# A change to a kernel

A Trainium2 kernel in Tile. Each change is traced through the code before it is run; then its result is given, and at the end why.

## The inputs

From the reference program:

~~~python
D_MODEL = 1024
BATCH = 1
SEQ = 1024
DEPTH = 1
M_HEADS = 4
M_HEAD_DIM = 128
M_WIDTH = M_HEADS * M_HEAD_DIM
M_CHUNK = 128
CONV_WIDTH = 4
N_HEADS = 8
N_KV_GROUPS = 2
N_REP = N_HEADS // N_KV_GROUPS
N_HEAD_DIM = 64
N_WIDTH = N_HEADS * N_HEAD_DIM
N_KV_WIDTH = N_KV_GROUPS * N_HEAD_DIM
CMP_BLOCK = 32
CMP_STRIDE = 16
CMP_HIDDEN = 2 * N_HEAD_DIM
SEL_BLOCK = 64
SEL_TOPK = 16
WINDOW = 512
NSA_Q_BLOCK = 64
REL_BUCKETS = 32
REL_MAX_DIST = 1024
N_BRANCH = 2
BRANCH_WIDTH = 512
D_FF = -(-8 * D_MODEL // (3 * 256)) * 256
RMS_EPS = 1e-6
BIG = 1e9
IN_SIZES = (M_WIDTH, M_WIDTH, M_WIDTH, M_WIDTH, M_HEADS, M_HEADS,
            N_WIDTH, 6 * N_KV_WIDTH, 3 * N_HEADS, N_BRANCH * D_MODEL)
D_IN_TOTAL = sum(IN_SIZES)
kernel_name = 'hybrid_mlstm_nsa_block'
_drawn_inputs = setup_inputs
def setup_inputs(seed: int = 0) -> dict:
    key = jax.random.key(seed)
    ks = jax.random.split(key, 20)
    nrm = lambda k, shape, scale: jax.random.normal(k, shape, jnp.float32) * scale
    x = nrm(ks[0], (BATCH, SEQ, D_MODEL), 1.0)
    g_norm_mix = 1.0 + nrm(ks[1], (DEPTH, D_MODEL), 0.02)
    w_in = nrm(ks[2], (DEPTH, D_MODEL, D_IN_TOTAL), D_MODEL ** -0.5)
    b_in = nrm(ks[3], (DEPTH, D_IN_TOTAL), 0.02)
    b_fgate = jnp.linspace(3.0, 6.0, M_HEADS, dtype=jnp.float32)[None, :] + nrm(ks[4], (DEPTH, M_HEADS), 0.1)
    conv_qk = nrm(ks[5], (DEPTH, CONV_WIDTH, 2 * M_WIDTH), CONV_WIDTH ** -0.5)
    g_mlstm_head = 1.0 + nrm(ks[6], (DEPTH, M_WIDTH), 0.02)
    pe_cmp = nrm(ks[7], (DEPTH, 2, CMP_BLOCK, N_HEAD_DIM), 0.1)
    w_cmp1 = nrm(ks[8], (DEPTH, 2, CMP_BLOCK * N_HEAD_DIM, CMP_HIDDEN), (CMP_BLOCK * N_HEAD_DIM) ** -0.5)
    w_cmp2 = nrm(ks[9], (DEPTH, 2, CMP_HIDDEN, N_HEAD_DIM), CMP_HIDDEN ** -0.5)
    rel_bias = nrm(ks[10], (REL_BUCKETS, N_HEADS), 0.5)
    w_branch = nrm(ks[11], (DEPTH, N_BRANCH, BRANCH_WIDTH, D_MODEL), BRANCH_WIDTH ** -0.5)
    w_out = nrm(ks[12], (DEPTH, D_MODEL, D_MODEL), D_MODEL ** -0.5)
    g_norm_ffn = 1.0 + nrm(ks[13], (DEPTH, D_MODEL), 0.02)
    w_gate = nrm(ks[14], (DEPTH, D_MODEL, D_FF), D_MODEL ** -0.5)
    w_up = nrm(ks[15], (DEPTH, D_MODEL, D_FF), D_MODEL ** -0.5)
    w_down = nrm(ks[16], (DEPTH, D_FF, D_MODEL), D_FF ** -0.5)
    g_final = 1.0 + nrm(ks[17], (D_MODEL,), 0.02)
    return {'x': x, 'g_norm_mix': g_norm_mix, 'w_in': w_in, 'b_in': b_in, 'b_fgate': b_fgate,
            'conv_qk': conv_qk, 'g_mlstm_head': g_mlstm_head, 'pe_cmp': pe_cmp, 'w_cmp1': w_cmp1,
            'w_cmp2': w_cmp2, 'rel_bias': rel_bias, 'w_branch': w_branch, 'w_out': w_out,
            'g_norm_ffn': g_norm_ffn, 'w_gate': w_gate, 'w_up': w_up, 'w_down': w_down, 'g_final': g_final}
def setup_inputs(seed=0):
    import zlib
    import numpy as np
    out = dict(_drawn_inputs(seed))
    spreads = {}
    factors = {'g_norm_mix': 4.534,
     'g_mlstm_head': 21.504,
     'pe_cmp': 4.225,
     'g_norm_ffn': 3.835,
     'g_final': 8.282,
     'b_in': 3.006}
    for name, (base, spread) in spreads.items():
        noise = np.random.default_rng([zlib.crc32(name.encode()), seed]).standard_normal(out[name].shape)
        drawn = base * np.exp(spread * noise) if base else spread * noise
        out[name] = __import__('jax').numpy.asarray(drawn.astype(out[name].dtype))
    for name, factor in factors.items():
        out[name] = (out[name] * factor).astype(out[name].dtype)
    return out
~~~

## The kernel

This version passes the check below. Parts that the changes do not touch are left out, as marked.

~~~python
from contextlib import ExitStack
import concourse.bass as bass
import concourse.tile as tile
from concourse import mybir
from concourse._compat import with_exitstack
from concourse.masks import make_identity
F32 = mybir.dt.float32
F32R = mybir.dt.float32r
AF = mybir.ActivationFunctionType
ALU = mybir.AluOpType
PSUM = bass.MemoryType.PSUM
P = 128
T = 1024
# ... lines 14 to 23 left out
C_MQ, C_MK, C_MV, C_MO, C_MI, C_MF = 0, 512, 1024, 1536, 2048, 2052
C_NQ, C_KV, C_NG, C_MG = 2056, 2568, 3336, 3360
C_KC, C_VC, C_KS, C_VS, C_KW, C_VW = (C_KV + 128 * j for j in range(6))
R_MQ, R_MO, R_NQ, R_KV, R_MG, R_CV, R_GH, R_PE, N_ROW = 0, 12, 16, 20, 26, 42, 74, 78, 110
# ... lines 28 to 40 left out
class Buf:
    def __init__(self, ap=None, prior=(), make=None):
        self.make = make
        self.ap, self.prior, self.w, self.r, self.over = ap, list(prior), [], [], False
        self.bank = None
class Step:
    def __init__(self, alts, fn, deps, writes, lat, rank, after):
        self.alts, self.fn, self.deps, self.writes = dict(alts), fn, deps, writes
        self.lat, self.rank, self.after, self.end, self.eng = lat, rank, after, None, None
class Plan:
    HOP, LOOK = 190.0, {"PE": 10, "SP": 60, "ACT": 60, "DVE": 60, "Pool": 60}
    def __init__(self, banks, look=None, slack=0.0, **clock):
        self.LOOK, self.slack = look or self.LOOK, slack
        self.clock = dict({"PE": 0.0, "ACT": 0.0, "DVE": 0.0, "Pool": 0.0, "SP": 0.0}, **clock)
        self.todo = {e: [] for e in self.clock}
        self.at, self.n, self.boost = {}, 0, 0
        self.landed = [0.0] * 8
        self.banks = [[ap, None] for ap in banks]
    def buf(self, keys=(), ap=None, prior=(), make=None):
        b = Buf(ap, prior, make)
        for k in keys:
            p = self.at.get(k)
            if p is not None and p not in b.prior:
                b.prior.append(p)
            self.at[k] = b
        return b
    def trail(self, b):
        return set(b.w + b.r) if b.w else set(b.r).union(*(self.trail(p) for p in b.prior))
    def step(self, alts, fn, reads=(), writes=(), lat=0.0, after=0.0, kb=0.0, nd=0):
        deps = {d for b in reads for d in b.w} | {d for b in writes for d in b.w + b.r}
        for b in writes:
            if not b.w:
                for p in b.prior:
                    p.over = True
                    deps |= self.trail(p)
        if any(b.over for b in (*reads, *writes)):
            raise RuntimeError("a region is used after it was given away")
        st = Step(alts, fn, deps, writes, lat, self.n - self.boost, after)
        st.kb, st.nd = kb, nd
# ... lines 80 to 97 left out
    def ready(self, st, eng, free, first):
        t = max(st.after, self.landed[st.nd - 9]) if st.nd else st.after
# ... lines 100 to 104 left out
        for d in st.deps:
            if d.end is None:
                return None
            t = max(t, d.end + d.lat + ((60.0 if eng == "PE" else 105.0) if d.eng == eng else self.HOP + self.slack * (eng == "PE")))
        return t
    def run(self):
        free = self.free_banks()
        while any(self.todo.values()):
# ... lines 113 to 135 left out
            for k in range(st.nd):
                t += st.alts[e] / st.nd
                self.landed.append(max(t + 1500.0, self.landed[-1]) + st.kb / st.nd * 4.1)
# ... lines 139 to 144 left out
def body(ctx, tc, a, out):
# ... lines 146 to 154 left out
    ident = cst[:, 0, :]
# ... lines 156 to 161 left out
    bigp = att_stack.enter_context(tc.tile_pool(name="bigp", bufs=1, side="right"))
# ... lines 163 to 169 left out
    COLS = con.tile([P, N_ROW], F32, name="COLS")
# ... lines 171 to 189 left out
    RND = Region(bigp, "RND", 1032)
    RMV = Region(bigp, "RMV", 1032)
    RSM = Region(bigp, "RSM", 740)
    TR = [Region(tqp, f"T{n}", 4096, F32R if n else F32) for n in range(3)]
# ... lines 194 to 201 left out
    def MVH():
        return by(RMV(), NT)
# ... lines 204 to 230 left out
    d_kc = [tc.dram_tile([P, T], F32, name=f"d_kc{j}") for j in range(2)]
    d_kh = [tc.dram_tile([P, T], F32, name=f"d_kh{j}") for j in range(2)]
    d_kl = [tc.dram_tile([P, T], F32, name=f"d_kl{j}") for j in range(2)]
    d_qh = [tc.dram_tile([P, T], F32, name=f"d_qh{j}") for j in range(4)]
    d_ql = [tc.dram_tile([P, T], F32, name=f"d_ql{j}") for j in range(4)]
    d_y = [tc.dram_tile([P, 4, T], F32, name=f"d_y{e}") for e in range(2)]
    d_ym = [tc.dram_tile([P, T], F32, name=f"d_ym{j}") for j in range(4)]
    d_yn = [tc.dram_tile([P, T], F32, name=f"d_yn{j}") for j in range(4)]
    d_h = [tc.dram_tile([P, D], F32, name=f"d_h{j}") for j in range(NT)]
    d_gu = [tc.dram_tile([P, T], F32, name=f"d_gu{j}") for j in range(NFF)]
    d_mg = [tc.dram_tile([P, T], F32, name=f"d_mg{j}") for j in range(16)]
    class Stream:
# ... lines 243 to 250 left out
        def add(self, src, shape, dst):
            self.jobs.append((src, shape, dst))
            return len(self.jobs) - 1
        def dma(self, upto):
            while self.nd <= min(upto, len(self.jobs) - 1):
                src, (n, m), _ = self.jobs[self.nd]
                t = self.pool.tile([P, T], F32, name=f"raw{self.nd}", tag="raw", bufs=self.bufs)
                v = t[:, 0:n * m].rearrange("p (n m) -> p n m", n=n)
                col = 0
                for s in (src if isinstance(src, list) else [src]):
                    w = s.shape[-1]
                    nc.sync.dma_start(v[:, :, col:col + w], s)
                    col += w
                self.raw[self.nd] = v
                self.base[self.nd] = t
                self.nd += 1
        def split(self, upto, pool=False):
            while self.ns <= min(upto, len(self.jobs) - 1):
# ... lines 269 to 271 left out
                dst = self.jobs[n][2]
                if dst is None:
                    hi, lo = (wpl.tile([P, *self.jobs[n][1]], F32R, name=f"w{e}{n}", tag=f"w{e}", bufs=2) for e in ("hi", "lo"))
                else:
                    hi, lo = dst()
                nc.scalar.activation(hi, v, AF.Copy)
# ... lines 278 to 287 left out
    def split_evict(hi, lo, src):
        nc.scalar.activation(hi, src, AF.Copy)
        nc.vector.tensor_tensor(lo, src, cast32(hi), ALU.subtract)
    def mm3(ps, ah, al, bh, bl, first, last):
        nc.tensor.matmul(ps, ah, bh, start=first, stop=False)
        nc.tensor.matmul(ps, ah, bl, start=False, stop=False)
        nc.tensor.matmul(ps, al, bh, start=False, stop=last)
# ... lines 295 to 315 left out
    def parity(ap, r):
        return ap.rearrange("p (j r c) -> p r j c", r=2, c=P)[:, r]
    FS = {}
    for q, (kh, r) in {1: (0, 0), 2: (1, 0), 3: (1, 1), 4: (0, 1)}.items():
        FS[q] = [t[r][:, 4 * kh:4 * kh + 4].rearrange("p k (j c) -> p k j c", c=P) for t in UT]
    XK = (10, 11, 12, 3)
    XS = [slot(n) for n in XK]
    TA = TR[0]()
    gB, BB, rows = TA[:, 0:1024], TA[:, 1024:1312], TA[:, 1312:1440][0:N_ROW, :]
    VT = [TA[:, 1536 + 256 * z:1792 + 256 * z] for z in range(2)]
    SQ = TA[:, 2048:2560].bitcast(mybir.dt.bfloat16)
    VS = [TR[1](F32R)[:, 512 * z:512 * z + 512].rearrange("p (n d) -> p n d", n=4) for z in range(2)]
    MVS = [RND()[:, 512 * z:512 * z + 512] for z in range(2)]
# ... lines 329 to 344 stand in the diff
    gq.dma_start(rows[20:26, :], rv(bin_[C_KV:C_KV + 768], 6))
    gq.dma_start(rows[26:42, :], rv(bin_[C_MG:C_MG + 2048], 16))
    gq.dma_start(rows[R_CV:R_CV + 32, :], a["conv_qk"].rearrange("j (n c) -> (j n) c", c=P))
    gq.dma_start(rows[R_GH:R_GH + 4, :], rv(a["g_mlstm_head"], 4))
    gq.dma_start(rows[R_PE:R_PE + 32, :], a["pe_cmp"].rearrange("j (o w) d -> (j o) (w d)", w=2))
    gq.dma_start(BF, a["b_fgate"].partition_broadcast(P))
    gq.memset(cast32(KHC), 0.0)
    gq.memset(cast32(KLC), 0.0)
    gq.memset(cast32(VHC), 0.0)
    gq.memset(RELT, 1.0)
    gq.dma_start(RELT[0:32, :], a["rel_bias"])
    PAIRS = [("qk", 0), ("kw", 0), ("qk", 1), ("cv", 0), ("qk", 2), ("mg", 0), ("qk", 3), ("nq", 0),
             ("mg", 2), ("nq", 2), ("o", 0), ("o", 2), ("mg", 4), ("mg", 6), ("mg", 8)]
    DSLOT = [11, 0, 11, 0, 11, 0, 11, 0, 0, 0, 4, 0, 4, 6, 0]
    HSLOT = {1: lambda r: slot(6 + r), 7: lambda r: slot(11 + r), 9: lambda r: (RND, RMV)[r]()[:, 0:1024],
# ... lines 360 to 382 left out
    pl = Plan([psp.tile([P, 512], F32, name=f"bk{n}", tag=f"bk{n}", bufs=1) for n in range(8)],
              {"PE": 160, "SP": 120, "ACT": 260, "DVE": 400, "Pool": 200}, 1000.0, ACT=2300.0, DVE=1000.0, SP=750.0, Pool=14000.0)
# ... lines 385 to 389 left out
    def step1(eng, cost, fn, reads=(), writes=(), **kw):
        return pl.step(((eng, cost),), lambda e: fn(), reads, writes, **kw)
    def ew(alts, out_, x, y, alu, reads, writes, **kw):
        return pl.step(alts, lambda e: ENG[e].tensor_tensor(out_(), x(), y(), alu), reads, writes, **kw)
    def dma(fn, reads=(), writes=(), kb=512.0, nd=1, **kw):
        return pl.step((("SP", 400.0 * nd),), lambda e: fn(), reads, writes, kb=kb, nd=nd, **kw)
# ... lines 396 to 404 left out
        return pl.buf([k for n in ns for k in keys_of(n)], True)
    ub = {}
    for q in (1, 2, 3, 4):
        for j in range(4):
            ub[q, j] = pl.buf([("U", q, j)], True)
    colb, gtb, dmv, dvh = (pl.buf((), True) for _ in range(4))
    bvb = pl.buf(["MVH"], True)
    rb = {"n": 0}
    def ring(fn, kb, nd=1, **kw):
        i = rb["n"]
        rb["n"] += 1
        b = pl.buf([("R", i % 3)], RAWP[i % 3])
        dma(lambda: fn(b.ap), (), [b], kb=kb, nd=nd, **kw)
        return b
    bx, stb = {}, {}
# ... lines 420 to 427 stand in the diff
    vsb = [pl.buf((), True) for z in range(2)]
    dcol = pl.buf((), True)
    def w_p0(z):
        k0, n, c0, w, at = ((0, 8, C_VS, P, 0), (0, 6, C_VW, 152, P), (6, 2, C_VW, 152, P))[z]
        v3 = lambda ap: ap[:, 0:n * w].rearrange("p (k c) -> p k c", k=n)
        b = ring(lambda ap: nc.sync.dma_start(v3(ap), wink[:, k0:k0 + n, c0:c0 + w]), n * w / 2.0)
        hi, lo = P0H[:, k0:k0 + n, at:at + w], P0L[:, k0:k0 + n, at:at + w]
        step1("ACT", n * w * 1.05, lambda: nc.scalar.activation(hi, v3(b.ap), AF.Copy), [b], [p0hb[z]])
# ... lines 436 to 442 stand in the diff
        b = ring(lambda ap: nc.sync.dma_start(by(ap, 2), wink[:, 2 * m:2 * m + 2, C_MV:C_MV + 512]), 512.0)
        hi, lo = MVW[0][m], MVW[1][m]
        step1("ACT", 1000.0, lambda: nc.scalar.activation(hi, by(b.ap, 2), AF.Copy), [b], [mvwb[m]])
        step1("DVE", 1140.0, lambda: nc.vector.tensor_tensor(lo, by(b.ap, 2), cast32(hi), ALU.subtract), [b], [mvwb[m]])
    def norm(i):
        st, x_ = STA[i % 3], XS[i % 4]
        sb = stb[i] = pl.buf([("st", i % 3)], True)
        v = nc.vector
        step1("ACT", 1150.0, lambda: nc.scalar.activation(SQ, x_, AF.Square, accum_out=st[:, 0:1]), bx[i], [sb, sqb])
        step1("DVE", 100.0, lambda: v.tensor_scalar(st[:, 0:1], st[:, 0:1], 1.0 / D, EPS, ALU.mult, ALU.add), (), [sb])
        step1("ACT", 130.0, lambda: nc.scalar.activation(st[:, 1:2], st[:, 0:1], AF.Sqrt), (), [sb])
        step1("DVE", 730.0, lambda: rstd_b(st), (), [sb])
# ... lines 455 to 461 stand in the diff
    def trans(i):
        cs = slice(P * (i // 2), P * (i // 2) + P)
        for z in range(2):
            pt = pl.buf()
            def go(z=z, pt=pt):
                for k in range(4):
                    nc.tensor.transpose(pt.ap[:, P * k:P * k + P], XS[i % 4][:, 512 * z + P * k:512 * z + P * k + P], ident)
            step1("PE", 650.0, go, [bx[i][z]], [pt], after=8000.0)
            hi, lo = (t[i % 2][:, 4 * z:4 * z + 4, cs] for t in UT)
            v = lambda pt=pt: by(pt.ap, 4)
            step1("ACT", 587.0, lambda hi=hi, v=v: nc.scalar.activation(hi, v(), AF.Copy), [pt], utile(i, z))
            step1("DVE", 605.0, lambda hi=hi, lo=lo, v=v: nc.vector.tensor_tensor(lo, v(), cast32(hi), ALU.subtract), [pt], utile(i, z))
    def p0(i):
        ps = pl.buf()
        cs = slice(P * (i // 2), P * (i // 2) + P)
        for z in range(2):
            def go(z=z):
                for k in range(4 * z, 4 * z + 4):
                    mm3(ps.ap[:, 0:288], UT[0][i % 2][:, k, cs], UT[1][i % 2][:, k, cs], P0H[:, k, :], P0L[:, k, :], k == 0, k == KT - 1)
            step1("PE", 12 * 133.0, go, utile(i, z) + p0hb + p0lb, [ps])
        vt, vs = VT[i % 2], VS[i % 2]
        vb, sb = vtb[i % 2], vsb[i % 2]
# ... lines 484 to 497 stand in the diff
            for o_, s_, x_, y_ in ((0, COLS, slice(4, 8), slice(0, 4)), (4, COLS, slice(R_MO + 1, R_MO + 4, 2), slice(R_MO, R_MO + 3, 2)),
                                   (6, COLS, slice(R_KV + 1, R_KV + 2), slice(R_KV, R_KV + 1)),
                                   (7, COLS, slice(R_KV + 4, R_KV + 5), slice(R_KV + 2, R_KV + 3)),
                                   (8, NQB, slice(1, 4, 2), slice(0, 3, 2)),
                                   (10, COLS, slice(R_MG + 1, R_MG + 10, 2), slice(R_MG, R_MG + 9, 2))):
                w_ = s_[:, x_].shape[-1]
                nc.vector.tensor_tensor(DB[:, o_:o_ + w_], s_[:, x_], s_[:, y_], ALU.subtract)
        step1("DVE", 1300.0, go, [pm], [colb])
    mvsb = [pl.buf((), True) for z in range(2)]
    def tail_mv(i):
        ps = pl.buf()
        pl.boost = -100 - 20 * i if i > 3 else 0
        for z in range(2):
            def go(z=z):
                cs = slice(P * (i // 2), P * (i // 2) + P)
                for k in range(4 * z, 4 * z + 4):
# ... lines 514 to 531 stand in the diff
        if i < 4:
            w_mv(i)
    cols()
    for i in range(NT):
# ... lines 536 to 542 stand in the diff
    for j in range(4):
        for z in range(2):
            dma(lambda j=j, z=z: nc.sync.dma_start(d_b12[z][:, :, j], cast32(FS[4][z][:, :, j])), [ub[4, j]], [db12], kb=256.0)
    RB, SB_, OB = {}, {}, {}
    cnt = {"r": 0, "o": 0}
    NPR = len(PAIRS)
    def load_raw(n, z):
        if n >= NPR:
            return
        RB[n, z] = ring(lambda ap: load_pairw(n, z, ap), 512.0, 2 if PAIRS[n][0] in ("qk", "kw") else 1)
    def sums(n, s):
        if (n, s) in SB_:
            return SB_[n, s]
# ... lines 556 to 560 left out
        b.at = lambda: half(s_, z)
# ... lines 562 to 574 left out
    def prep(n, q):
# ... lines 576 to 586 left out
        if PAIRS[n][0] == "nq":
            step1("ACT", 525.0, lambda: nc.scalar.activation(h, src(), AF.Copy, scale=-0.125), [r], [b])
            step1("DVE", 605.0, lambda: nc.vector.scalar_tensor_tensor(l, src(), -0.125, cast32(h), ALU.mult, ALU.subtract), [r, b], [b])
        else:
            step1("ACT", 525.0, lambda: nc.scalar.activation(h, src(), AF.Copy), [r], [b])
# ... lines 592 to 602 left out
    def dests(n):
        if n not in DST:
            s = DSLOT[n]
            olds = {r: [pl.at[k] for k in keys_of(s + r) if k in pl.at] for r in range(2)}
            DST[n] = {(r, c): pl.buf([("S", s + r, c)], True, prior=[b for b in olds[r] if not hasattr(b, "row")])
# ... lines 608 to 612 left out
    def product(n, q):
# ... lines 614 to 616 left out
        ps = pl.buf()
        for z in range(2):
# ... lines 619 to 622 left out
            step1("PE", 6 * 226.7, go, [o] + fb(q), [ps])
# ... lines 624 to 629 left out
    def evict(n, q, ps, b_, db):
# ... lines 631 to 633 left out
            step1("DVE", 605.0, lambda: nc.vector.tensor_tensor(y.at(), p3(), x.at(), ALU.add), [ps, x], [y])
        if q == 1:
            y = d[0, 0]
            step1("ACT", 587.0, lambda: nc.scalar.activation(y.at(), p3(), AF.Identity, bias=b_), [ps, colb], [y])
# ... lines 638 to 643 left out
            step1("DVE", 662.0, lambda: nc.vector.scalar_tensor_tensor(y.at(), p3(), db, x.at(), ALU.add, ALU.add), [ps, x], [y])
# ... lines 645 to 678 left out
    def gates():
        iT, fT, e_, u, ln = (S[2]()[0:32, P * z:P * z + P] for z in range(5))
        r_, zz = (RMV()[0:32, 512 + P * z:512 + P * z + P] for z in range(2))
# ... lines 682 to 689 left out
        g("DVE", 300.0, g1, [gtb])
        pg = pl.buf()
        def g2():
            for z in range(2):
                nc.tensor.transpose(pg.ap[0:32, P * z:P * z + P], GIF[:, z].rearrange("p c h -> p (c h)"), ident)
        g("PE", 220.0, g2, (), [pg])
# ... lines 696 to 705 left out
        g("DVE", 130.0, lambda: v.tensor_scalar(u, e_, 1.0, None, ALU.add))
# ... lines 707 to 722 left out
        def g7():
            nc.tensor.transpose(pr.ap[0:1, 0:32], GPK[:, 0:1], ident[0:32, 0:32])
            nc.tensor.transpose(pr.ap[0:1, 32:64], GPK[:, 1:2], ident[0:32, 0:32])
        g("PE", 200.0, g7, (), [pr])
# ... lines 727 to 733 left out
        g("PE", 150.0, lambda: nc.tensor.transpose(pc.ap[0:32, 0:1], GMP[:, 0:8, :].rearrange("p c h -> p (c h)"), ident[0:1, 0:1]), (), [pc])
# ... lines 735 to 745 left out
        dma(g11, [gscb], [dms], kb=32.0)
        pq = pl.buf()
        def g12():
            nc.tensor.transpose(pq.ap[:, 0:32], iT, ident[0:32, 0:32])
            nc.tensor.transpose(pq.ap[:, 32:64], e_, ident[0:32, 0:32])
        step1("PE", 200.0, g12, [gscb], [pq])
# ... lines 752 to 758 left out
    for t in (1, 2, 3):
        for j in range(4):
            x = pl.buf([("T", t, j)], True)
            tb[t, j] = [pl.buf([("TE", t, j, e)], True, prior=[x] + x.prior) for e in range(2)]
    for j in range(4):
        tb[4, j] = [pl.buf((), True, prior=[ub[4, j]]) for e in range(2)]
# ... lines 765 to 768 left out
    def tsplit(t, j, src, b):
        hb, lb = tb[t, j]
        hi = lambda: (FS[4] if t == 4 else TB(t))[0][:, :, j]
        lo = lambda: (FS[4] if t == 4 else TB(t))[1][:, :, j]
        step1("ACT", 525.0, lambda: nc.scalar.activation(hi(), src(), AF.Copy), [b], [hb])
# ... lines 774 to 795 left out
    pl.boost = 60
    preps(4)
    pl.boost = 0
    mvhb = pl.buf(["MVH"], True, prior=[gmv])
# ... lines 800 to 802 left out
    def rel_rows():
        OH = lambda s: slot(6 + s // 2)[0:33, 480 * (s % 2):480 * (s % 2) + 480]
        ohb = sbuf(6, 7)
        dma(lambda: [nc.sync.dma_start(slot(6 + z)[0:33, 0:960], a["oh"][:, 960 * z:960 * z + 960]) for z in range(2)], (), [ohb], kb=250.0, nd=2)
# ... lines 807 to 810 left out
        pl.step((("PE", 3600.0),), four, [ohb], pbs)
        for s, pb in enumerate(pbs):
# ... lines 813 to 815 left out
            step1("DVE", 560.0, lambda pb=pb, ra=ra: nc.vector.tensor_copy(ra(), pb.ap[0:NH, 0:480]), [pb], [rr])
            dma(lambda ra=ra, sl=sl: nc.sync.dma_start(d_row[:, sl], ra()), [rr], [drow], kb=15.0)
        for h in range(NH):
            dma(lambda h=h: nc.sync.dma_start(d_rep[h], d_row[h, :].partition_broadcast(P)), [drow], [drep], kb=1500.0)
# ... lines 820 to 822 left out
    QK = {}
    def conv(n):
# ... lines 825 to 827 left out
        for r in range(2):
# ... lines 829 to 835 left out
            step1("ACT", 1060.0, lambda acc=acc, x=x, w=w: nc.scalar.activation(acc(), x(), AF.Copy, scale=w(3)), rd, [b])
            for z in range(1, 4):
                step1("DVE", 1200.0, lambda acc=acc, x=x, w=w, z=z: nc.vector.scalar_tensor_tensor(
                    acc()[:, z:T], x()[:, 0:T - z], w(3 - z), acc()[:, z:T], ALU.mult, ALU.add), rd, [b])
# ... lines 840 to 846 left out
        step1("ACT", 4700.0, silu, (), bs + [gtb] * (h == 0))
        if h == 0:
            step1("DVE", 1350.0, lambda: nc.vector.reciprocal(GT[:, :, 0:24], GT[:, :, 0:24]), (), [gtb])
        QK[h] = bs
    def finish(n):
# ... lines 852 to 854 left out
        if nm == "qk":
            pl.boost = -60
            conv(n)
            pl.boost = 0
        elif nm in ("kw", "nq"):
            for r in range(2):
# ... lines 861 to 864 left out
                step1("ACT", 1000.0, lambda hi=hi, v=v: nc.scalar.activation(hi(), v(), AF.Copy), rows_[r], [hb])
# ... lines 866 to 868 left out
        else:
# ... lines 870 to 876 left out
            for r in range(2):
                v = lambda r=r: slot(DSLOT[n] + r)
                if nm == "o":
# ... lines 880 to 882 left out
                    step1("ACT", 1000.0, lambda yv=yv, v=v: nc.scalar.activation(rnd(v()), yv(), AF.Copy), [hb], rows_[r])
# ... lines 884 to 889 left out
    def head(h):
        qb, kb = QK[h]
        q3, k3 = ((lambda r=r: by(slot(4 + 2 * (h % 2) + r), NT)) for r in range(2))
        hm = pl.buf(["MVH"], True) if h else mvhb
        dma(lambda: nc.sync.dma_start(MVH()[:, :, 0:MD], d_mv[:, h]), [dmv], [hm], kb=512.0)
# ... lines 895 to 902 left out
        def masks(cp):
            mbb[cp], sbb[cp] = pl.buf([("MB", cp % 2)], True), pl.buf([("SB", cp % 2)], True)
            r0 = d_MS[h + 8 * cp:h + 8 * cp + 1, :]
            dma(lambda: nc.sync.dma_start(by(half(10, cp % 2), 2), bass.AP(tensor=r0.tensor, offset=r0.offset, ap=[[0, P], [8 * P, 2], [1, 2 * P]])),
                [dms], [mbb[cp], sbb[cp]], kb=512.0)
            pl.step((("DVE", 342.0),), lambda e: ENG[e].tensor_tensor(
                MB(cp), causal[:, None, :].to_broadcast([P, 2, P]), MB(cp), ALU.subtract), (), [mbb[cp]])
            step1("DVE", 190.0, lambda: nc.vector.tensor_copy(dec[:, 2 * cp:2 * cp + 2], SB(cp)[:, :, 127]), [sbb[cp]], [decb[cp]])
            pl.step((("DVE", 342.0),), lambda e: ENG[e].tensor_tensor(
                SB(cp), q3()[:, 2 * cp:2 * cp + 2], SB(cp), ALU.mult), [qb], [sbb[cp]])
        def st_a(c):
            pa_ = pab[c] = pl.buf([("pa", c % 2)])
            def go():
                nc.tensor.matmul(pa_.ap[:, 0:128], k3()[:, c, :], q3()[:, c, :], start=True, stop=True)
                nc.tensor.transpose(pa_.ap[:, 128:256], k3()[:, c, :], ident)
            step1("PE", 340.0, go, [qb, kb], [pa_])
# ... lines 919 to 925 left out
            step1("DVE", 205.0, lambda: nc.vector.tensor_tensor(pt.at(), pa_.ap[:, 0:128], ea(), ALU.mult), [pa_, e_], [pt])
            pl.step((("ACT", 333.0),), lambda e: (
                nc.vector.tensor_scalar(kw.at(), pa_.ap[:, 128:256], ea()[:, 127:128], None, ALU.mult) if e == "DVE" else
                nc.scalar.activation(kw.at(), pa_.ap[:, 128:256], AF.Copy, scale=ea()[:, 127:128])), [pa_, e_], [kw])
        def st_b(c):
            v_ = lambda: MVH()[:, c, :]
            if c < NT - 1:
                pu = pab[c]
                step1("PE", 225.0, lambda: nc.tensor.matmul(pu.ap[:, 256:256 + MD + 1], kwb[c].at(), v_(), start=True, stop=True), [kwb[c], hm], [pu])
                cn = cnb[c] = pl.buf([("CN", c % 3)], CNB[c % 3])
                if c == 0:
                    step1("DVE", 205.0, lambda: nc.vector.tensor_copy(cn.ap, pu.ap[:, 256:256 + MD + 1]), [pu], [cn])
                else:
                    step1("DVE", 258.0, lambda: nc.vector.scalar_tensor_tensor(
                        cn.ap, cnb[c - 1].ap, dec[:, c:c + 1], pu.ap[:, 256:256 + MD + 1], ALU.mult, ALU.add), [pu, cnb[c - 1], decb[c // 2]], [cn])
# ... lines 941 to 945 left out
            step1("PE", 225.0 if c == 0 else 450.0, go, [ptb[c], hm] + ([sbb[c // 2], cnb[c - 1]] if c else []), [pn])
            pl.step((("ACT", 310.0),), lambda e: (
                nc.scalar.activation(ND()[:, c, :], pn.ap[:, 0:MD + 1], AF.Copy) if e == "ACT" else
# ... lines 949 to 984 left out
        for z in range(2):
            py = pl.buf()
            ym, ya = pl.buf([("S", 8, z)], True), lambda z=z: half(8, z)
            def go(z=z, py=py):
                for c in range(4):
                    nc.tensor.transpose(py.ap[:, P * c:P * c + P], hn()[:, 4 * z + c, :], ident)
            step1("PE", 440.0, go, [nd], [py])
            gh = COLS[:, R_GH + h:R_GH + h + 1]
            pl.step((("ACT", 586.0),), lambda e, py=py, ya=ya, gh=gh: (
                nc.scalar.activation(ya(), py.ap, AF.Copy, scale=gh) if e == "ACT" else
                nc.vector.tensor_scalar(ya(), py.ap, gh, None, ALU.mult)), [py], [ym])
            dma(lambda z=z, ya=ya: nc.sync.dma_start(d_ym[h][:, 512 * z:512 * z + 512], ya()), [ym], [dym], kb=256.0)
    FLB = []
    def compress():
# ... lines 999 to 1004 left out
        dma(w2load, (), [w2b], kb=200.0, nd=2)
# ... lines 1006 to 1013 left out
        def load_kx(j):
            kxb[j] = sbuf(10, 11)
            def go():
                src = d_kc[j].rearrange("(g p) t -> p g t", g=2)
                nc.sync.dma_start(KX()[0:64, :, :], src)
                nc.sync.dma_start(KX()[64:128, :, 0:T - 1], src[:, :, 1:T])
            dma(go, [dkc], [kxb[j]], kb=1024.0, nd=2)
# ... lines 1021 to 1024 left out
        def flat(j, o):
            o4 = o // 4
            if o % 4 == 0:
                flb[j, o4] = pl.buf([("fl", o4)], True, prior=[f0] + f0.prior if j == 0 else ())
            pc = R_PE + 16 * j + o
            src = lambda: KX()[:, :, 2 * o:2 * o + 16 * 62 + 1:16]
            dst = lambda: by(fl(o), 2)
            pl.step((("DVE", 238.0), ("ACT", 398.0)), lambda e: (
                nc.vector.tensor_scalar(dst(), src(), COLS[:, pc:pc + 1], None, ALU.add) if e == "DVE" else
                nc.scalar.activation(dst(), src(), AF.Identity, bias=COLS[:, pc:pc + 1])), [kxb[j]], [flb[j, o4]])
        def hidden(j, o4, ph):
# ... lines 1036 to 1038 left out
            step1("PE", 4 * 225.0, go, [flb[j, o4], w1b[j, o4 // 2]], [ph])
# ... lines 1040 to 1044 left out
        for j in range(2):
# ... lines 1046 to 1056 left out
            if j == 0:
                step1("PE", 225.0, lambda po=po: nc.tensor.matmul(po.ap[:, 0:126], w2()[:, 0, :], hs(), start=True, stop=True), [w2b, hsb], [po])
                p3 = lambda po=po: po.ap[:, 0:126].rearrange("p (g c) -> p g c", g=2)
                hi, lo = KHC[:, :, 0:NCMP], KLC[:, :, 0:NCMP]
            else:
# ... lines 1062 to 1064 left out
                step1("PE", 250.0, two, [w2b, hsb], [po])
                p3 = lambda po=po: po.ap[0:NCMP, 0:128].rearrange("p (g d) -> p g d", g=2)
                hi, lo = VHC[0:NCMP, :, 0:64], VHC[0:NCMP, :, 64:128]
            step1("ACT", 300.0, lambda hi=hi, p3=p3: nc.scalar.activation(hi, p3(), AF.Copy), [po], [cmpb])
            step1("DVE", 300.0, lambda hi=hi, lo=lo, p3=p3: nc.vector.tensor_tensor(lo, p3(), cast32(hi), ALU.subtract), [po], [cmpb])
# ... lines 1070 to 1077 left out
    VREG = [(S[3], 8), (RND, 8), (RMV, 8), (RSM, 5), (S2B, 3)]
# ... lines 1079 to 1102 left out
    def load_f(p, r, w, eng):
        h = 2 * p + r
        t_, o_, n_ = (fbt(r), 127, T) if not w else (FWT[r](), FX + 127, 640)
# ... lines 1106 to 1120 left out
    def first_loads():
        gq = nc.gpsimd
        b = {n: sbuf(n) for n in (4, 6, 10, 11, 12)}
        gl(2, lambda: load_q(0, 0, gq), [dqq[0]], [b[4]])
        gl(4, lambda: load_k(0, 1, gq), [dkk], [b[10], b[11], b[12]])
# ... lines 1126 to 1128 left out
        b.update({n: pl.buf(keys_of(n), True, prior=FLB) for n in (8, 9)})
        gl(2, lambda: load_q(0, 1, gq), [dqq[0]], [b[5]])
        dma(lambda: load_f(0, 1, 0, nc.sync), [drep], [b[7]])
        gl(4, lambda: load_k(0, 0, gq), [dkk], [b[8], b[9]])
    FWT = {}
    def last_loads():
        b = sbuf(2)
        FWT[1] = lambda: S[2]()
        dma(lambda: load_f(0, 1, 1, nc.sync), [drep], [b], kb=320.0)
# ... lines 1138 to 1145 left out
    def first_merge():
        n = j_mg[MG0]
        b = pl.buf([("R", 0)], RAWP[0])
        src = ws.jobs[n][0]
        v8 = lambda t: t.rearrange("p (k c) -> p k c", k=KT)
        dma(lambda: nc.sync.dma_start(v8(b.ap), src), (), [b])
        hi, lo = (OPT[z].rearrange("p a (k c) -> p (a k) c", c=P) for z in (1, 2))
        hb, lb = (pl.buf([("O", z, y) for y in range(2)], True) for z in (1, 2))
        step1("ACT", 1000.0, lambda: nc.scalar.activation(hi, v8(b.ap), AF.Copy), [b], [hb])
# ... lines 1155 to 1162 left out
    for n in range(NPR):
        for x in SEQ[n]:
            pl.boost = 80
            preps(next(i for i, y in enumerate(plist) if y not in run) + 4)
            run.add(x)
            pl.boost = 0
# ... lines 1169 to 1185 left out
    with ExitStack() as sc:
# ... lines 1187 to 1256 left out
        def s_job(u, kind, r):
# ... lines 1258 to 1265 left out
            s = psC.tile([P, T], F32, name=f"S{u}{kind}{r}", tag="S", bufs=2)
# ... lines 1267 to 1269 left out
            e = cp.tile([P, T if b == 1 else 640], F32, name=f"E{u}{kind}{r}", tag="E" + kind, bufs=4)
# ... lines 1271 to 1302 left out
        def scale(u, part):
# ... lines 1304 to 1310 left out
            def one(b, r, eng="DVE"):
                n = (ncmp(i), P * (i + 1), P * nwin(i))[b]
                e = EX[u, "c"][:, r, 0:n] if b == 0 else EX[u, "w" if b == 2 else "s", r][:, 0:n]
                if eng == "ACT":
                    nc.scalar.activation(e, e, AF.Copy, scale=RS[u][:, r, b:b + 1])
                else:
                    nc.vector.tensor_scalar(e, e, RS[u][:, r, b:b + 1], None, ALU.mult)
            todo = [(first, None)]
            for b in ((2, 0) if part == 0 else (1,)):
                for r in range(2):
                    todo.append((lambda eng="DVE", b=b, r=r: one(b, r, eng), (u, b) if r == 1 else None))
# ... lines 1322 to 1338 left out
        def t_job(u, gi, grp, last):
# ... lines 1340 to 1344 left out
            pt = psC.tile([P, 2, 2 * P], F32, name=f"T{u}_{gi}", tag="T", bufs=2)
            for z, (b, kb) in enumerate(grp):
                for r in range(2):
                    e = EX[u, "c"][:, r, :] if b == 0 else EX[u, "w" if b == 2 else "s", r][:, P * kb:P * kb + P]
                    nc.tensor.transpose(pt[:, z, P * r:P * r + P], e, ident)
            hl = []
            def high():
                hl.append(cp.tile([P, 2, 2 * P], F32R, name=f"TH{u}_{gi}", tag="TH", bufs=NTH))
                nc.scalar.activation(hl[0][:, 0:m], pt[:, 0:m], AF.Copy)
# ... lines 1354 to 1356 left out
            def pv():
# ... lines 1358 to 1360 left out
                for z, (b, kb) in enumerate(grp):
                    if b == 0:
                        vv = VHC[:, g, :]
                    else:
                        vv = vhl(kb + (max(0, i - 4) if b == 2 else 0), 2 * (b - 1) + g)
# ... lines 1366 to 1368 left out
                if last:
                    os_ = cp.tile([P, 256], F32, name=f"os{u}", tag="os", bufs=2)
                    def out_copy():
                        nc.scalar.activation(os_, po, AF.Copy)
                        dst = d_yn[p].rearrange("(r d) t -> d r t", r=2)[:, :, P * i:P * i + P]
                        half = lambda z: os_[64 * z:64 * z + 64, :].rearrange("d (r t) -> d r t", r=2)
                        nc.sync.dma_start(dst, half(0))
                        while low_half:
                            low_half.pop()()
                        low_half.append(lambda: nc.gpsimd.dma_start(dst, half(1), accum_op=ALU.add))
# ... lines 1379 to 1389 left out
        chain = {"S": [], "T": [], "V": []}
        queues = {"PE": [], "ACT": [], "DVE": []}
        clock = {"PE": 0.0, "ACT": 0.0, "DVE": 0.0}
# ... lines 1393 to 1402 left out
        def build_s(u):
            p, i = units[u]
            ops = {}
            for k, r in (("w", 0), ("w", 1), ("s", 0), ("s", 1)):
# ... lines 1407 to 1418 left out
                if u >= 2:
                    deps.append(("T", u - 2, b))
# ... lines 1421 to 1423 left out
                so = push(Op("PE", cost, deps, emit, (u, 1)))
# ... lines 1425 to 1444 left out
        def build_t(u, ops):
# ... lines 1446 to 1448 left out
            for gi, (part, grp) in enumerate(gr):
# ... lines 1450 to 1455 left out
                deps += chain["T"]
                t = push(Op("PE", 214.0 * m, deps, emit, (u, 0), "T"))
                chain["T"] = [t]
# ... lines 1459 to 1464 left out
                t.extra = ("T", lo)
# ... lines 1466 to 1472 left out
                pv = push(Op("PE", 428.0 * m / 2, dp, emit_pv, (u, 3)))
# ... lines 1474 to 1479 left out
        def dep_op(d):
            if isinstance(d, tuple):
                if d[0] == "T":
# ... lines 1483 to 1514 left out
        def place_dense(t):
            ev, evict = next(cd)
            dn["mid"] = evict is None
            end = clock["PE"] = t + 3 * MM
# ... lines 1519 to 1522 left out
            if evict is not None:
                e = dn["next"][0]
                pe = Op("PE", 3 * MM, [], None, (-1, 0))
# ... lines 1526 to 1534 left out
        LOOK = {"PE": 24, "ACT": 24, "DVE": 40}
        while any(queues.values()):
            best = None
            for e in queues:
# ... lines 1539 to 1549 left out
                if e == "PE" and not dn["done"] and dense_at() is not None:
                    dst = max(clock["PE"], dense_at())
                    if cand is None or cand[2] > dst + 120.0:
                        cand = ((dst, (999, 0)), None, dst)
# ... lines 1554 to 1602 left out
    def own(key, pool, shape, dt, tag):
        if key not in held or held[key].dtype != dt:
            held[key] = pool.tile([P, *shape], dt, name=f"{tag}_{len(held)}_{dt.name}", tag=tag, bufs=1)
# ... lines 1606 to 1632 left out
        return pl.buf(keys_of(n), make=lambda: slot_ap(n, dt))
    def piece(c):
        n, z = divmod(c, 2)
        return pl.buf(half_keys(n, z), make=lambda: slot_ap(n, F32)[:, z, :])
# ... lines 1637 to 1639 left out
        return pl.buf(half_keys(n, z), make=lambda: f32(n)[:, z, :])
    def ukeys(e, ks, rs, js):
        return [("U", e, k, r, j) for k in ks for r in rs for j in js]
    pl = Plan([PS[:, n, :] for n in range(8)], {"PE": 60, "SP": 60, "ACT": 100, "DVE": 140, "Pool": 60}, 1000.0)
# ... lines 1644 to 1652 left out
    def split_steps(hi, lo, src, reads, writes, lo_alts=V, hi_cost=525.0):
        act(hi_cost, hi, src, AF.Copy, reads, writes)
        ew(lo_alts, lo, src, lambda: cast32(hi()), ALU.subtract, reads + writes, writes)
    def dma(dst, src, reads=(), writes=(), kb=256.0, **kw):
        pl.step((("SP", 400.0),), lambda e: nc.sync.dma_start(dst(), src()), reads, writes, kb=kb, nd=1, **kw)
    def dma_add(dst, src, writes, lat, reads=(), kb=256.0, after=0.0):
        pl.step((("Pool", 1000.0),), lambda e: nc.gpsimd.dma_start(dst(), src(), accum_op=ALU.add), reads, writes, lat=lat, kb=kb, nd=1, after=after)
# ... lines 1660 to 1666 left out
    vb = pl.buf(ukeys("L", range(8), range(2), range(4)), True)
# ... lines 1668 to 1670 left out
    def weights(t):
        hb, lb = pl.buf(keys_of(31 + t % 2), True), pl.buf(keys_of(33 + t % 2), True)
        if t > 1:
            raw = 28 + t - 2
            rb = pl.buf(keys_of(raw), True)
            if t > 2:
                dma(lambda: wv(f32(raw)), lambda: wbr[:, 4:8, 2 * P * (t - 1):2 * P * t], (), [rb], kb=512.0, after=6500.0)
            act(1000.0, lambda: wat(t, 0, F32R), lambda: f32(raw), AF.Copy, [rb], [hb])
# ... lines 1679 to 1689 left out
    def yload(k, h):
# ... lines 1691 to 1693 left out
        else:
            dma(lambda: y.ap, lambda: d_yn[k - 4][:, 512:1024], (), [y], after=5500.0 if k == 7 else 0.0)
        hb, lb = pl.buf(half_keys(k, h), True), pl.buf(half_keys(8 + k, h), True)
        act(525.0, lambda: slot_ap(k, F32R)[:, h, :], lambda: y.ap, AF.Copy, [y], [hb])
        ew(V, lambda: slot_ap(8 + k, F32R)[:, h, :], lambda: y.ap, lambda: cast32(slot_ap(k, F32R))[:, h, :], ALU.subtract, [y, hb], [lb])
        yb[k, h] = [hb, lb]
    def branch0(d, h):
        ps = pl.buf()
# ... lines 1702 to 1704 left out
        pl.step((("PE", 12 * 226.7),), go, wb[0] + [vb], [ps])
        ew(V, lambda: mixed(d, h), lambda: ps.ap, lambda: mixed(d, h), ALU.mult, [ps], [mxb[d, r, h] for r in range(2)])
    def branch1(t, h):
        for d in (2 * t - 2, 2 * t - 1):
            hs = slice(512 * h, 512 * h + 512)
            g, ps = gpiece(), pl.buf()
            dma(lambda g=g: g.ap, lambda d=d: d_mg[8 + d][:, hs], (), [g], after=6500.0 if t > 2 or h else 0.0)
# ... lines 1712 to 1715 left out
            pl.step((("PE", 12 * 226.7),), go, wb[t] + [x for k in range(4, 8) for x in yb[k, h]], [ps])
# ... lines 1717 to 1725 left out
    def wo_load(n, kh, ch):
        b = wo_tile(n)
        dma(lambda: b.ap, lambda: wo_blk(kh, ch), (), [b], kb=1024.0, after=6500.0)
    def wo_add(n, kh, ch):
        b = WT[n]
        dma_add(lambda: b.ap, lambda: wo_blk(kh, ch), [b], 12000.0, kb=1024.0)
# ... lines 1732 to 1748 left out
    def prepare(q, w, kk, src, reads):
# ... lines 1750 to 1753 left out
        act(525.0, lambda: f(ap(0)), src, AF.Copy, reads, [hb])
# ... lines 1755 to 1767 left out
        pl.step((("DVE", 670.0),), lambda e: nc.vector.scalar_tensor_tensor(out_(), x(), -1.0, y(), ALU.mult, ALU.subtract), reads, writes)
# ... lines 1769 to 1780 left out
    def wprod(q, j, ps, first=True, last=True):
# ... lines 1782 to 1786 left out
        pl.step((("PE", 12 * 226.7),), go, [x for w in "AB" for kk in range(4) for x in opb[q, w, kk][:2]], [ps])
# ... lines 1788 to 1798 left out
        src = a["x"][P * i:P * i + P, 512 * c:512 * c + 512]
        dma_add(lambda: b.ap, lambda: src, [b], 8500.0, reads)
    def post(r, c, j, ps, of=None, form=1):
# ... lines 1802 to 1813 left out
    def rstd_steps(*rows):
        at = lambda c: sml[:, rows[0]:rows[-1] + 1:2, c:c + 1] if len(rows) > 1 else sml[:, rows[0], c:c + 1]
        w = [stb[i] for i in rows]
# ... lines 1817 to 1828 left out
    def stt(out_, x, i, g, reads, writes, two=False):
        if two:
            pl.step((("ACT", 520.0),), lambda e: nc.scalar.activation(out_(), x(), AF.Copy, scale=sml[:, i, 4:5]),
# ... lines 1832 to 1834 left out
        pl.step((("DVE", 670.0),), lambda e: nc.vector.scalar_tensor_tensor(out_(), x(), sml[:, i, 4:5], g(), ALU.mult, ALU.mult),
                [stb[i]] + reads, writes)
# ... lines 1837 to 1852 left out
        src = d_h[i][:, 512 * c:512 * c + 512]
# ... lines 1854 to 1912 left out
        src = a["w_up" if m % 2 else "w_gate"].rearrange("(k p) c -> p k c", p=P)
# ... lines 1914 to 1954 left out
            pl.step((("DVE", 670.0),), lambda e: nc.vector.scalar_tensor_tensor(b.ap, b.ap, -1.0, g.ap, ALU.mult, ALU.mult), [g], [b])
# ... lines 1956 to 1961 left out
        ps = pl.buf()
# ... lines 1963 to 2114 left out
    pl.boost = 80
# ... lines 2116 to 2123 left out
    pl.boost = 0
# ... lines 2125 to 2147 left out
    def load(src, reads=()):
# ... lines 2149 to 2163 left out
    def more(b, src, reads=()):
# ... lines 2165 to 2173 left out
        ps = [pl.buf() for _ in range(4)]
# ... lines 2175 to 2213 left out
            pl.step((("DVE", 400.0),), lambda e: nc.vector.tensor_scalar(o[1].ap, o[1].ap, c(4), None, ALU.mult), w, [o[1]])
# ... lines 2215 to 2227 left out
    at = lambda b: (lambda: b.ap)
# ... lines 2229 to 2232 left out
    ps = product(a1, xx)
# ... lines 2234 to 2242 left out
    ps = product(a3, yy)
# ... lines 2244 to 2251 left out
    ps = product(a1, xx)
# ... lines 2253 to 2257 left out
    ps = product(a3, xx)
# ... lines 2259 to 2265 left out
    ps = product(a4, xx)
# ... lines 2267 to 2279 left out
    ps = product(a2, zz)
# ... lines 2281 to 2290 left out
    ps = [pl.buf() for _ in J]
# ... lines 2292 to 2323 left out
    for off, dist, hi in ((0, d1, 1024), (FX, d2, 512)):
# ... lines 2325 to 2336 left out
    data = {k: np.ascontiguousarray(np.asarray(inputs[k]).reshape(s)) for k, s in _SHAPES.items()}
# ... lines 2338 to 2346 left out
~~~

## The check

Each version is built for the chip and then run in the instruction-level simulator with its race detector on. The run must end, and the outputs must be finite and agree with the reference within bounds. A version can fail by a data race, a semaphore race, a deadlock, NaN or inf, wrong values, a read of memory that it has not written, or a refusal by the build. The simulator fills memory that was never written with NaN and refuses most reads of bytes that still belong to an earlier tile. Tile gives a tile its slot at its first write; tiles of one tag take their slots in the order in which the code first writes them, while other ready work may be reordered; a deadlock over slots is found when the kernel is built. The race detector takes semaphore waits and drains, with what follows from them, as order. Queue order serves between TensorE's matmuls and transposes, except in the row-tile case below; on another engine it does not order a compute instruction's write after an earlier compute instruction's read, whatever the distance. It also counts as data races, when nothing orders them, two engines on one PSUM bank and 32-partition quadrant, reads included; two matmuls from different row tiles of one tiling mode into one bank and quadrant; and two Pool instructions in which different Q7 cores both read or both write the same 16 partitions, the cores being counted from each operand's start partition. A wait on an engine's compute instruction covers its earlier compute instructions. Most reads of SBUF or PSUM bytes last written under another tensor's name are refused, padding included.

## Change 1, to the kernel above

~~~diff
--- before.py
+++ after.py
@@ -329,16 +329,20 @@
     BV = RMV()[:, 0:512]
     MIR = GIF.rearrange("p z c h -> p (z c h)").rearrange("p (k c) -> p k c", k=KT)
     RAWP = [wpl.tile([P, T], F32, name=f"rp{z}", tag="raw", bufs=3) for z in range(3)]
+    ONE, GROW = TA[0:1, 3872:4000], TA[0:1, 2560:3872]
+    VROW = RMV()[0:1, 512:1024]
+    one = lambda v: v.rearrange("(n c) -> n c", n=1)
+    nc.vector.memset(ONE, 1.0)
+    nc.scalar.dma_start(GROW[:, 0:1024], one(a["g_norm_mix"]))
     nc.scalar.dma_start(cst, a["cst"].rearrange("p (n c) -> p n c", n=2))
-    nc.scalar.dma_start(gB, a["g_norm_mix"].partition_broadcast(P))
     nc.scalar.activation(warm, eps, AF.Sqrt)
     bin_ = a["b_in"]
     gq = nc.gpsimd
     gq.dma_start(MIR, wink[:, :, C_MI:C_MI + 8])
-    gq.dma_start(BB[:, 0:128], bin_[C_VS:C_VS + P].partition_broadcast(P))
-    gq.dma_start(BB[:, 128:280], bin_[C_VW:C_VW + 152].partition_broadcast(P))
-    gq.dma_start(BB[:, 280:288], bin_[C_MI:C_MI + 8].partition_broadcast(P))
-    gq.dma_start(BV, bin_[C_MV:C_MV + 512].partition_broadcast(P))
+    gq.dma_start(GROW[:, 1024:1152], one(bin_[C_VS:C_VS + P]))
+    gq.dma_start(GROW[:, 1152:1304], one(bin_[C_VW:C_VW + 152]))
+    gq.dma_start(GROW[:, 1304:1312], one(bin_[C_MI:C_MI + 8]))
+    gq.dma_start(VROW, one(bin_[C_MV:C_MV + 512]))
     rv = lambda v, n: v.rearrange("(n c) -> n c", c=P)
     gq.dma_start(rows[0:16, :], rv(bin_[0:2048], 16))
     gq.dma_start(rows[16:20, :], rv(bin_[C_NQ:C_NQ + 512], 4))
@@ -420,8 +424,12 @@
     def xb(i):
         n = XK[i % 4]
         bx[i] = [pl.buf([("MB", z), ("SB", z)] if n == 10 else [("S", n, z)], True) for z in range(2)]
-        dma(lambda: nc.sync.dma_start(XS[i % 4], a["x"][P * i:P * i + P, :]), (), bx[i], kb=1152.0 if i == 1 else 512.0)
-    sqb, gbb = pl.buf((), True), pl.buf((), True)
+        dma(lambda: nc.sync.dma_start(XS[i % 4], a["x"][P * i:P * i + P, :]), (), bx[i], kb=512.0)
+    sqb, gbb, bbb = pl.buf((), True), [pl.buf((), True) for z in range(2)], pl.buf((), True)
+    def spread(dst, src, b, after):
+        ps, n = pl.buf(), dst.shape[-1]
+        step1("PE", 1.77 * n, lambda: nc.tensor.matmul(ps.ap[:, 0:n], ONE, src, start=True, stop=True), (), [ps], after=after)
+        step1("DVE", 80.0 + 1.05 * n, lambda: nc.vector.tensor_copy(dst, ps.ap[:, 0:n]), [ps], [b])
     vtb = [pl.buf((), True) for z in range(2)]
     p0hb = [pl.buf([("T", 3, j) for j in range(4)] if z == 0 else (), True) for z in range(4)]
     p0lb = [pl.buf((), True) for z in range(4)]
@@ -436,7 +444,7 @@
         step1("DVE", n * w * 1.12, lambda: nc.vector.tensor_tensor(lo, v3(b.ap), cast32(hi), ALU.subtract), [b, p0hb[z]], [p0lb[z]])
     def w_mi():
         hi, lo = P0H[:, :, 280:288], P0L[:, :, 280:288]
-        step1("ACT", 200.0, lambda: nc.scalar.activation(hi, MIR, AF.Copy), (), p0hb[3:], after=7000.0)
+        step1("ACT", 200.0, lambda: nc.scalar.activation(hi, MIR, AF.Copy), (), p0hb[3:], after=8500.0)
         step1("DVE", 180.0, lambda: nc.vector.tensor_tensor(lo, MIR, cast32(hi), ALU.subtract), p0hb[3:], p0lb[3:])
     mvwb = [sbuf((4, 5, 6, 7)[m], (8, 9, 0, 1)[m]) for m in range(4)]
     def w_mv(m):
@@ -455,7 +463,7 @@
         for z in range(2):
             ds_ = slice(512 * z, 512 * z + 512)
             step1("DVE", 605.0, lambda ds_=ds_: v.scalar_tensor_tensor(x_[:, ds_], x_[:, ds_], st[:, 2:3], gB[:, ds_], ALU.mult, ALU.mult),
-                  [sb, gbb], [bx[i][z]], after=7500.0)
+                  [sb, gbb[z]], [bx[i][z]])
     def utile(i, z=None):
         j, r = divmod(i, 2)
         return [ub[q, j] for q in ((1, 2), (4, 3))[r]][slice(None) if z is None else slice(z, z + 1)]
@@ -484,14 +492,14 @@
         def add():
             nc.vector.tensor_tensor(vt, ps.ap[:, 0:256], BB[:, 0:256], ALU.add)
             nc.vector.tensor_tensor(GT[:, i, :], ps.ap[:, 256:288], BB[:, 256:288], ALU.add)
-        step1("DVE", 440.0, add, [ps, gbb], [vb, gtb], after=14000.0)
+        step1("DVE", 440.0, add, [ps, bbb], [vb, gtb])
         v4 = vt.rearrange("p (n d) -> p n d", n=4)
         step1("ACT", 325.0, lambda: nc.scalar.activation(vs[:, :, 0:64], v4, AF.Copy), [vb], [sb])
         step1("DVE", 342.0, lambda: nc.vector.tensor_tensor(vs[:, :, 64:128], v4, cast32(vs[:, :, 0:64]), ALU.subtract), [vb], [sb])
         dma(lambda: nc.sync.dma_start(d_vhl[:, i], cast32(vs)), [sb], [dvh], kb=256.0)
     def cols():
         pm = pl.buf()
-        step1("PE", 200.0, lambda: nc.tensor.transpose(pm.ap[:, 0:N_ROW], rows, ident[0:N_ROW, 0:N_ROW]), [gbb], [pm], after=20000.0)
+        step1("PE", 200.0, lambda: nc.tensor.transpose(pm.ap[:, 0:N_ROW], rows, ident[0:N_ROW, 0:N_ROW]), [bbb], [pm], after=20000.0)
         def go():
             nc.vector.tensor_copy(COLS, pm.ap[:, 0:N_ROW])
             nc.vector.tensor_scalar(NQB, COLS[:, R_NQ:R_NQ + 4], -0.125, None, ALU.mult)
@@ -514,18 +522,27 @@
                     mm3(ps.ap, UT[0][i % 2][:, k, cs], UT[1][i % 2][:, k, cs], MVW[0][k // 2][:, k % 2, :], MVW[1][k // 2][:, k % 2, :], k == 0, k == KT - 1)
             step1("PE", 12 * 226.7, go, utile(i, z) + mvwb[2 * z:2 * z + 2], [ps])
         pl.boost = 0
-        step1("DVE", 605.0, lambda: nc.vector.tensor_tensor(MVS[i % 2], ps.ap, BV, ALU.add), [ps, bvb], [mvsb[i % 2]], after=14000.0)
+        step1("DVE", 605.0, lambda: nc.vector.tensor_tensor(MVS[i % 2], ps.ap, BV, ALU.add), [ps, bvb], [mvsb[i % 2]])
         dma(lambda: nc.sync.dma_start(d_mv[:, :, i], MVS[i % 2].rearrange("p (h d) -> p h d", h=MH)), [mvsb[i % 2]], [dmv], kb=256.0)
+    for z in range(2):
+        spread(gB[:, 512 * z:512 * z + 512], GROW[:, 512 * z:512 * z + 512], gbb[z], 3300.0)
+    w_p0(0)
     xb(0)
+    w_p0(1)
+    w_p0(2)
+    w_mi()
     xb(1)
-    w_mi()
-    for z in range(3):
-        w_p0(z)
     xb(2)
+    pl.boost = -30
+    spread(BB, GROW[:, 1024:1312], bbb, 9000.0)
+    spread(BV, VROW, bvb, 12500.0)
+    pl.boost = 0
     xb(3)
     for i in range(NT):
+        pl.boost = 40 if i == 0 else 0
         norm(i)
         trans(i)
+        pl.boost = 0
         if i + 4 < NT:
             xb(i + 4)
         p0(i)
@@ -536,7 +553,7 @@
         tail_mv(i)
     pl.at["ND"] = pl.buf((), True, prior=mvsb)
     for j in range(4):
-        pl.at["T", 1, j] = pl.buf((), True, prior=[sqb, gbb, colb] + vtb)
+        pl.at["T", 1, j] = pl.buf((), True, prior=[sqb, bbb, colb] + gbb + vtb)
         pl.at["T", 2, j] = pl.buf((), True, prior=p0lb + vsb)
         pl.at["T", 3, j] = pl.buf((), True, prior=p0hb)
     db12 = pl.buf((), True)
~~~

### Trace

1. Diff by hunk.
   - Setup: adds `ONE` (TA cols 3872:4000, partition 0), `GROW` (TA cols 2560:3872), `VROW` (RMV cols 512:1024, partition 0). One DVE memset is added; five broadcast DMAs become single-row DMAs.
   - `xb`: the `kb` estimate becomes 512. `gbb` becomes a pair, `bbb` is new, and `spread` does a K=1 matmul into a bank then a DVE copy.
   - `w_mi`: `after` goes from 7000 to 8500.
   - `norm`: reads `gbb[z]`, `after` dropped.
   - `p0`, `cols`: read `bbb`; `p0` drops its `after`.
   - `tail_mv` drops `after`. Spreads are inserted, `xb`/`w_p0`/`w_mi` are reordered, boosts change.
   - `T,1` priors become sqb, bbb, colb, gbb pair, vtb.

2. Do the new TA columns overlap live data? TA holds gB 0:1024, BB 1024:1312, rows 1312:1440, VT 1536:2048, SQ 2048:2560 (512 fp32 words as bf16). GROW starts at 2560 and is 1312 wide, ending at 3872; ONE ends at 4000, and the region is 4096 wide. The printed TA views are disjoint from them. Left-out setup lines could use TA too; nothing printed does.

3. RMV: BV is 0:512, VROW 512:1024, region width 1032. MVS lies in RND, not RMV. The later printed users of RMV cols 512 and up are `gates` (`RMV()[0:32, 512 + P * z:...]`) and HSLOT 9. Gates work on the GIF/GT data from all eight `p0` trips, while `spread(BV, ...)` is created before the first `norm`, so VROW is read first in the printed order.

4. Shapes of the DMAs. `one` turns a 1-D vector into [1, n]. g_norm_mix fills GROW 0:1024. The VS slice of 128 goes to 1024:1152, the VW slice of 152 to 1152:1304, the MI slice of 8 to 1304:1312. In order these are BB's old 0:128, 128:280, 280:288. `GROW[:, 1024:1312]` is 288 wide, equal to BB. VROW takes C_MV, 512 values. `a["g_norm_mix"]` was accepted by `partition_broadcast(P)` into [128,1024], so it has 1024 values, which fits a 1-D tensor. The bytes and their order are preserved.

5. Who writes each operand before its first read? The ONE memset and all row DMAs are issued at setup, before `pl` exists; the spread matmuls are emitted only when the plan runs. They read the same tiles TA and RMV under the same names, so Tile sees read-after-write from DVE, the scalar queue and the Pool queue, and generates the waits. The plan's `after=3300`, `9000` and `12500` are time estimates, not synchronisation. If the DMA lands later, PE simply stalls at a Tile semaphore.

6. Matmul legality. The stationary operand is ONE [1,128], the moving operand is [1,512] or [1,288], both fp32 and both at partition 0, so K=1 and M=128. Output is 128 partitions by at most 512 fp32, exactly one 2 KiB bank, matching the Trainium skill's one-bank rule. `start=True, stop=True` clears the written bits first, so stale PSUM is overwritten. Result is 1.0 × v per partition, with a single product per sum. Both operands are plain F32 (`F32R if n else F32` gives T0 as F32), so no rounded dtype enters. Values reach gB, BB and BV as before to fp32 accuracy.

7. Bank conflicts: could a K=1 row tile meet a K=128 matmul in one bank? Each spread takes its own `pl.buf()`. Its lone writer is one PE step and its lone reader the DVE copy. A later PE owner of that bank must wait for the DVE read, which itself waited for the K=1 matmul, so the two matmuls are separated by semaphores. The DVE copy reads [128, n] from PSUM to SBUF in fp32, a legal form.

8. Plan dependencies by trip.
   - `gbb[0]` and `gbb[1]` get their DVE writes before any `norm`.
   - Trip i=0: `norm(0)` reads `sb, gbb[z]` for the matching 512 columns of gB; `p0(0)` reads `bbb`, written by the spread created before the loop.
   - Trips 3 and 7 are the same, with XS and STA rotated.
   - `tail_mv(0..7)` all read `bvb`, now with a writer created earlier.
   - `cols` transposes `rows`; it never read gB, and its row DMAs are tracked by Tile. `bbb` only orders it.

9. Does the removal of `after=7500` or `14000` drop a wait? `after` enters `ready` as `t = max(st.after, ...)`, a model time. The real wait on broadcast data was Tile's. Now the consumer waits on the DVE copy, which waits on PE, which waits on the DMA. Nothing real is lost.

10. `bvb` is keyed "MVH". It has no prior at creation, so its first write gives nothing away. `mvhb = pl.buf(["MVH"], True, prior=[gmv])` comes later and picks up the last "MVH" holder. The "used after it was given away" error needs a later read or write of bvb; all `tail_mv` steps are made before.

11. Suspicion: `spread(BV, ...)` reads ONE inside TA, yet its destination `bvb` is not among the priors of `("T", 1, j)`. If a T1 write re-made TR[0] before that matmul, the new tile would need the slot that ONE's tile still holds, and the build could deadlock. T1 writers carry the trail of `vtb` and `sqb`, which includes all eight norms and all eight `p0` adds. The BV spread has no dependency except a free bank, an early rank (boost -30 shifts it only thirty places) and a 12.5 µs start. For it to follow trip 7's `p0` it would have to be skipped while hundreds of later-ranked PE steps ran. The exact chooser is left out, but `after` and rank point well before T1. GROW's own readers feed gbb and bbb, which are in the list.

12. Reordering of the loads. The ring order is still w_p0(0), (1), (2), then `w_mv`, so RAWP[0], [1], [2] are first written in the same order under tag "raw". `xb` uses slots 10, 11, 12, 3, apart from `mvwb` (0, 1, 4 to 9), so moving `xb(0)` after `w_p0(0)` changes no prior. `w_mi` still fills p0hb[3] and p0lb[3] before `p0(0)` is created.

13. Deadlock: PE may block on Pool DMAs for BB and VROW. Those DMAs write fresh columns and need nothing from PE or DVE in the plan, so no cycle forms. `bbb` and `gbb` are single-direction dependencies. Space: no new tile is created.

14. Boosts: norm/trans of trip 0 take +40, reset to 0 before `p0`; `tail_mv` sets and resets its own. Ranks reorder choices only within dependencies.

15. Weighing: no certain fault stands. The riskiest new access is the K=1 matmul on ONE for BV against the later T1 reuse; the `vtb`/`sqb` priors and the early rank of the spread keep T1 after it. Next is an unseen user of TA 2560:4000 or RMV 512:1024. The forecast is that the version passes.

Verdict before the run: it passes the check (chance of passing: 85 in 100).

### Result

The version passed the check.

## Why change 1 passed

A near version read memory that it had not written, or went out of bounds:

~~~text
RuntimeError: Attempt to read data for sbuf tensor T0_0_111 (id: 37) accessed memory that's uninitialized
~~~

From that version to this one:

~~~diff
--- before.py
+++ after.py
@@ -534,8 +534,14 @@
     xb(1)
     xb(2)
+    pl.boost = -30
+    spread(BB, GROW[:, 1024:1312], bbb, 9000.0)
+    spread(BV, VROW, bvb, 12500.0)
+    pl.boost = 0
     xb(3)
     for i in range(NT):
+        pl.boost = 40 if i == 0 else 0
         norm(i)
         trans(i)
+        pl.boost = 0
         if i + 4 < NT:
             xb(i + 4)
@@ -543,7 +549,4 @@
         if i < 4:
             w_mv(i)
-        if i == 0:
-            spread(BB, GROW[:, 1024:1312], bbb, 7500.0)
-            spread(BV, VROW, bvb, 9000.0)
     cols()
     for i in range(NT):
~~~

The place most likely to break is the first read of `BB` in `p0(0)`. `step` builds dependencies when it is created: `deps = {d for b in reads for d in b.w}`. A reader of `bbb` created before any writer gets no edge. Here `spread(BB, GROW[:, 1024:1312], bbb, 9000.0)` stands before `for i in range(NT):`, so the add in `p0(0)`, with reads `[ps, bbb]`, depends on the DVE copy into `BB`. The rule comes from the code.

The near version made that call under `if i == 0:`, after `p0(0)`. There `bbb.w` was still empty, so nothing placed the copy before the add. The message names `T0_0_111`; `TA = TR[0]()` is the T0 region and `BB` is its columns 1024:1312. The message does not name the instruction pair, but that add is the likely reader. Tile's tracking could not help, because it orders accesses as they are issued and the read was issued first.

`BV` was less exposed: every `tail_mv` step is created after the loop's first trip in both versions. `gbb` has its writers ahead of both.

On a chip. No chip run of this version is shown, and a pass in the simulator leaves that open.

The trace in hindsight. The forecast was right. Step 8 decided it: "`p0(0)` reads `bbb`, written by the spread created before the loop". It did not state that a reader created first gets no edge, and step 15 called another access the riskiest.

Step 11 is false in "hundreds of later-ranked PE steps": through trip 7's `p0` each trip creates two PE steps in `trans` and two in `p0`, 32 in eight trips; the `tail_mv` steps add 16 and `cols` one, 49 in all. Its conclusion leans on the left-out chooser. Step 3's list of later printed users of RMV columns 512 and up is incomplete: `MVH()` is `by(RMV(), NT)`, so its blocks reach past column 512, and `VREG` lists `(RMV, 8)`. For `MVH` this does no harm, because `mvhb` takes the "MVH" key after `bvb` and so follows the copy into `BV`.

The pass settles, for the simulator, step 11's doubt about `ONE` and the doubt in steps 2 and 15 about unseen users of the new columns.

To carry over. When a constant's producer becomes a step in a planner that takes dependencies from writes already recorded, check that the producer is created before the first step that reads it; an `after` time does not replace that edge.
